# A change to a kernel

A Trainium2 kernel in raw Bass. Each change is traced through the code before it is run; then its result is given, and at the end why.

## The inputs

From the reference program:

~~~python
D_MODEL = 1024
BATCH = 1
SEQ = 512
DEPTH = 1
DEC_BATCH = 8
DEC_SEQ = 4
PAST_LEN = 1024
PAGE_SIZE = 128
GLA_HEADS = 4
GLA_DK = 64
GLA_DV = 128
GLA_GATE_RANK = 16
GLA_TAU = 16.0
GLA_CHUNK = 16
GLA_WIDTH = GLA_HEADS * GLA_DV
NSA_HEADS = 8
NSA_KV_GROUPS = 2
NSA_REP = NSA_HEADS // NSA_KV_GROUPS
NSA_DH = 64
NSA_WIDTH = NSA_HEADS * NSA_DH
KV_WIDTH = NSA_KV_GROUPS * NSA_DH
CMP_STRIDE = 16
CMP_LEN = 2 * CMP_STRIDE
SEL_BLOCK = 64
SEL_PER = SEL_BLOCK // CMP_STRIDE
SEL_TOP_N = 16
WINDOW = 512
Q_BLOCK = 64
D_FF = 2816
CONV_W = 3
RMS_EPS = 1e-6
BIG = 1e30
IN_SIZES = (GLA_HEADS * GLA_DK, GLA_HEADS * GLA_DK, GLA_WIDTH, GLA_GATE_RANK, GLA_WIDTH,
            NSA_WIDTH, KV_WIDTH, KV_WIDTH, KV_WIDTH, KV_WIDTH, KV_WIDTH, KV_WIDTH, 3 * NSA_HEADS)
D_IN = sum(IN_SIZES)
kernel_name = "hymba_gla_nsa_convffn_step"
~~~

The reference program's inputs, by name, type and shape:

~~~text
x_prompt: float32 [1, 512, 1024]
x_sample: float32 [8, 4, 1024]
cache_kv: float32 [1, 80, 128, 4, 2, 64]
cache_win: float32 [1, 8, 512, 2, 2, 64]
state_gla: float32 [1, 8, 4, 64, 128]
state_conv: float32 [1, 8, 2, 2816]
page_table: int32 [8, 8]
c_prompt: float32 [1, 1024]
c_sample: float32 [8, 1024]
norm1: float32 [1, 1024]
norm2: float32 [1, 1024]
w_ada: float32 [1, 1024, 6144]
b_ada: float32 [1, 6144]
w_in: float32 [1, 1024, 2856]
w_gla_a: float32 [1, 16, 256]
b_gla_a: float32 [1, 256]
gla_norm: float32 [1, 512]
q_norm: float32 [1, 64]
kc_norm: float32 [1, 64]
ks_norm: float32 [1, 64]
kw_norm: float32 [1, 64]
w_ck: float32 [1, 32, 64, 64]
w_cv: float32 [1, 32, 64, 64]
nsa_norm: float32 [1, 512]
w_out: float32 [1, 1024, 1024]
w_up: float32 [1, 1024, 2816]
w_gate: float32 [1, 1024, 2816]
conv_w: float32 [1, 3, 2816]
conv_b: float32 [1, 2816]
w_down: float32 [1, 2816, 1024]
~~~

## The kernel

This version passes the check below. Parts that the changes do not touch are left out, as marked.

~~~python
import math
from contextlib import ExitStack
import numpy as np
import concourse.bass as bass
from concourse import mybir
F32 = mybir.dt.float32
I32 = mybir.dt.int32
F32R = mybir.dt.float32r
ALU = mybir.AluOpType
ACT = mybir.ActivationFunctionType
AX = mybir.AxisListType
P = 128
D = 1024
KD = D // P
SEQ = 512
NB = 8
TS = 4
NS = NB * TS
TURNS = 2
SPT = NB // TURNS
PR = SPT * 8 * TS
TOK = SEQ + NS
HALF = TOK // 2
QT = SEQ // P
# ... lines 25 to 28 left out
H = 4
DK = 64
DV = 128
CH = 16
NCH = P // CH
G = 2
R = 4
DH = 64
# ... lines 37 to 46 left out
SEQS = 1 + NB
BAND = 32
# ... lines 49 to 78 left out
def constant_columns():
    at, cols = 0, {}
    for name, width in (("ident", P), ("eps", 1), ("fold", BAND), ("tri", P), ("tri16", P), ("stri", NS), ("stri16", NS),
                        ("seqmask", NB), ("dist", SEQ), ("cbias", QT * G * R * 32), ("cmask", QT * 32),
# ... lines 83 to 89 left out
STATES = EC + NB * 2 * DV
def constants():
# ... lines 92 to 97 left out
    put("ident", np.eye(P))
# ... lines 99 to 108 left out
    b, s = np.arange(NS) // TS, np.arange(NS) % TS
# ... lines 110 to 113 left out
    row, turn_seq = np.arange(PR) % NS, np.arange(PR) // NS
    rs, rt = slope[row // TS][:, None], (row % TS)[:, None]
# ... lines 116 to 118 left out
    seen = (col[None, None] // TS == its) & (col % TS <= rt[:, :, None])
    put("nbias", np.where(seen, rs[:, :, None] * (rt[:, :, None] - col % TS), BIG).reshape(PR, -1))
# ... lines 121 to 123 left out
    g = np.arange(PR) // (R * TS)
    put("group", (g[:, None] == g[None]) & (row[:, None] % TS == row[None] % TS))
    put("seqmask", b[:, None] == np.arange(NB)[None])
# ... lines 127 to 133 left out
        self.eng, self.sem, self.base, self.n, self.i, self.per = eng, sem, 0, 0, None, 0
# ... lines 135 to 138 left out
        at = self.base + self.n
        self.eng.wait_ge(self.sem, at if self.i is None else self.i * self.per + at)
    def link(self, ins):
        self.mark(ins)
        self.settle()
    def enter(self, i, per):
        self.base, self.n, self.i, self.per = self.base + self.n, 0, i, per
# ... lines 146 to 148 left out
def hybrid_layer(nc, A, out, cst):
    scr_gate = nc.dram_tensor("scr_gate", (SPT, G * R, TS, 3, TURNS), F32, kind="Internal").ap()
    with ExitStack() as ctx:
# ... lines 152 to 157 left out
        bank = [twin[n][:, h, :] for n, h in ((0, 0), (0, 1), (1, 0), (1, 1), (2, 0), (3, 0), (3, 1), (2, 1))]
        wide = twin[3]
        span = [b[:, :, :].rearrange("p h n -> p (h n)")[:, 512 - HALF:512 - HALF + TOK] for b in twin]
        shapes = {
# ... lines 162 to 164 left out
            "gr": [P, H, TOK],
# ... lines 166 to 173 left out
        def rounded(ap):
            return bass.AP(tensor=same_place[ap.tensor.name], offset=ap.offset, ap=ap.ap)
# ... lines 176 to 186 left out
        gss = sb("gss", [P, TILES, H + 1])
        table = sb("table", [1, NB * PAGES], I32)
        x = room[:, 14000:14000 + TILES * D].rearrange("p (t d) -> p t d", d=D)
        def at(a, *shape, rows=P):
            n = 1
            for s in shape:
                n *= s
            v = room[0:rows, a:a + n]
            if len(shape) == 2:
                return v.rearrange("p (a b) -> p a b", b=shape[1])
            if len(shape) == 3:
                return v.rearrange("p (a b c) -> p a b c", b=shape[1], c=shape[2])
            return v
        def const(name, rows=P):
            return cs[0:rows, CC[name][0]:CC[name][1]]
# ... lines 202 to 205 left out
        def per_seq(ap):
            return ap.rearrange("p (b t) -> p b t", t=TS) if len(ap.shape) == 2 \
                else ap.rearrange("p k (b t) -> p k b t", t=TS)
        ident, eps = const("ident"), const("eps")
        zf = z[:, :, :].rearrange("p a b -> p (a b)")
        rf = ring[:, :, :].rearrange("p a b -> p (a b)")
        cond, cexp = at(0, P, rows=SEQS * KD), at(1024, P, rows=SEQS * KD)
        frows = qk[0:20, :, :].rearrange("p a b -> p (a b)")[:, 0:DF]
        rows = at(9984, P, rows=74)
        xn, junk = at(4864, TILES, D), at(10112, D)
        kgain = at(13856, 2, DH)
        silu = [at(a, 2, TOK) for a in (10144, 11776)]
        srow = [at(1920 + 512 * n, 512) for n in range(2)]
        garow = at(768, 512)
        arow = [at(n, 512) for n in (1408, 256, 1408, 18608, 12832, 13344)]
        qn = [at(a, G * R * DH) for a in (4096, 4608, 5120, 11808, 12320)]
        sqj = [at(16560 + 512 * n, 512) for n in range(2)]
        gqk = at(3328, 4, TOK)
        gaT = at(5504, TOK, rows=17)
        la, lt = at(6048, TILES, 256), at(7328, TILES, 256)
        bT = at(8608, 2, TOK)
        qe, qg = at(9696, 2, SEQ), at(10720, 2, TOK)
        decay = [at(11808, NCH, P), at(6048, NCH, P)]
        keyc = [at(12832, NCH, P), at(7072, NCH, P)]
        ref = at(8096, 2, QT, NCH)
# ... lines 231 to 237 stand in the diff
        vm = [at(6048, 4, H * DV, rows=NS), at(9696, 4, H * DV, rows=NS)]
        wga = at(11264, 256, rows=17)
        wp = [rf[:, SLOT + 2048 * kv:SLOT + 2048 * (kv + 1)].rearrange("p (j e) -> p j e", j=CST) for kv in range(2)]
        praw = at(12128, 2, G, P)
        hb = at(0, 2 * R, SEQ)
        osq = [hb[:, 2 * r, :] for r in range(R)]
        pt = [[at(4096 + (2 * n + g) * PTW, PTW) for g in range(G)] for n in range(2)]
        cpt = at(10752, G, SEQ)
        kcn, ksq, krs = at(11776, 32), at(11808, 32), at(11840, 32)
        vcr = at(12000, P)
        csc = at(12128, QT, G * R * 32)
        cmn, crs = at(13152, QT * G * R), at(13184, QT * G * R)
        smn, srs, sfac = at(13216, 8), at(13224, 8), at(13232, 8)
        orr = z[:, 3, Z_Q:Z_Q + SEQ]
        ones = at(18432, P)
        sc = [z[:, n, Z_Q:Z_Q + SEQ] for n in range(4)] + [feat[:, n, 0:SEQ] for n in range(4)]
        kpage = [at(14336, 3072), rf[:, 0:3072]]
        kwin = [at(17408, 4, P), at(17920, 4, P), at(18608, 4, P)]
        def key_page(b, n):
# ... lines 257 to 276 left out
        xt, xst = at(8192, QT, D), at(12288, D, rows=NS)
# ... lines 278 to 281 left out
        ys = [at(18352 + n * P, P, rows=NS) for n in range(6)] + [zf[0:NS, 8672 + n * P:8672 + (n + 1) * P] for n in range(2)]
        act = at(0, FT, TOK)
        cv = zf[:, 0:2 * TOK].rearrange("p (a b) -> p a b", a=2)
        cin = zf[:, 1088:1088 + 2 * NB * 6].rearrange("p (a b) -> p a b", a=2)
# ... lines 286 to 306 left out
        def down_tile(s, k):
            c = k // KD
            low, high = down_part(s, c)
            w = slice((k - PARTS[c][0]) * P, (k - PARTS[c][0] + 1) * P)
# ... lines 311 to 327 left out
        ld_s0, vm_ok, sg_out, sg_ok = map(sem, ("ld_s0", "vm_ok", "sg_out", "sg_ok"))
# ... lines 329 to 361 left out
        def pt_home(u):
            r, br, t, g = ATT[u]
            first = pt[br][g][:, t * P:(t + 1) * P]
            return bass.AP(tensor=first.tensor, offset=first.offset, ap=[first.ap[0], [384, t + 1], [1, P]])
# ... lines 366 to 380 left out
        SPLIT = [ROWED[0]] + ROWED[2:]
# ... lines 382 to 424 left out
        def piece_home(p):
# ... lines 426 to 428 left out
            half = slice(w // 3 * 512, (w // 3 + 1) * 512)
            blocks = slice(w // 3 * 32, (w // 3 + 1) * 32)
# ... lines 431 to 449 left out
        def _(sp):
# ... lines 451 to 453 left out
            for name, first, n in (("norm1", 0, 8), ("norm2", 8, 8), ("b_ada", 16, 48), ("gla_norm", 66, 4)):
                sp.dma_start(rows[first:first + n, :],
                             A[name].rearrange("l (k p) -> (l k) p", p=P)).then_inc(ld_rows, 16)
            for name, row in (("kc_norm", 64), ("q_norm", 65)):
                for g in range(G):
                    sp.dma_start(rows[row:row + 1, g * DH:(g + 1) * DH], A[name]).then_inc(ld_rows, 16)
            nsa_rows = A["nsa_norm"].rearrange("l (g r d) -> (l r) g d", g=G, r=R)
            for g in range(G):
                sp.dma_start(rows[70:74, g * DH:(g + 1) * DH], nsa_rows[:, g, :]).then_inc(ld_rows, 16)
# ... lines 463 to 470 left out
            for n, item in enumerate(STREAM):
# ... lines 472 to 491 left out
                if n == 8:
                    sp.dma_start(s0, A["state_gla"].rearrange("l b (p hh) d e -> (l hh d) b p e", p=2)).then_inc(ld_s0, 16)
# ... lines 494 to 515 left out
            def load_keys(b, pages):
# ... lines 517 to 521 left out
                for n, page in enumerate(pages):
# ... lines 523 to 525 left out
                    sp.dma_start(key_page(b, n), cache[bass.ds(page, 1), :, 0:384].rearrange("a p c -> (a p) c")).then_inc(
# ... lines 527 to 535 left out
            for b in range(NB):
                load_keys(b, numbers.pop(b))
                if b < 2 or 3 <= b < NB - 2:
# ... lines 539 to 544 left out
            for n in range(KD):
# ... lines 546 to 555 left out
                col = slice(n * P, (n + 1) * P)
                sp.dma_start(slot[:, 0:H, :], w_out[0:H * DV, col].rearrange(
                    "(k p) n -> p k n", p=P)).then_inc(ld_w[s], 16)
                for g in range(G):
                    sp.dma_start(slot[g * DH:(g + 1) * DH, H:KD, :],
                                 w_out[H * DV + g * R * DH:H * DV + (g + 1) * R * DH, col].rearrange(
# ... lines 562 to 580 left out
            def store_result(n):
                sp.wait_ge(res_ok[n % 2], 2 * (n // 2) + 2)
                col = slice(n * P, (n + 1) * P)
# ... lines 584 to 597 left out
            sp.wait_ge(st_gate, 16 * NB)
# ... lines 599 to 603 left out
        def _(pool):
# ... lines 605 to 608 left out
            pool.dma_start(win_s[0, :, 0:WIN - TS].rearrange("b k a g d -> b (k a g d)"),
                           A["cache_win"][0, :, TS:WIN].rearrange("b k a g d -> b (k a g d)")).then_inc(st, 16)
# ... lines 611 to 619 left out
            for b in range(NB // 2):
                pool.tensor_scalar(vm[0][:, b, :], z[0:NS, QT, 0:H * DV], const("seqmask", NS)[:, b:b + 1], None,
                                   ALU.mult).then_inc(vm_ok, 1)
            pool.wait_ge(sg_out, 2)
            for b in range(NB // 2):
                pool.tensor_scalar(vm[1][:, b, :], z[0:NS, QT, 0:H * DV],
                                   const("seqmask", NS)[:, NB // 2 + b:NB // 2 + b + 1], None,
                                   ALU.mult).then_inc(vm_ok, 1)
            pool.wait_ge(o_ok, 2 * QT)
            pool.dma_start(out[6].rearrange("l b (p hh) d e -> (l b hh d) p e", p=2), S).then_inc(st_gla, 16)
            pool.wait_ge(gla_over, 1)
            pool.dma_start(out[7].rearrange("l b (p hh) d e -> (l hh d) b p e", p=2), s0).then_inc(st_gla, 16)
# ... lines 632 to 640 left out
            for b in range(NB):
                pool.dma_start(scr_gate[b % SPT, :, :, :, b // SPT].rearrange("h t j -> t j h"),
                               gates[b * TS:(b + 1) * TS, QT, :].rearrange("t (j h) -> t j h", j=3)).then_inc(st_gate, 16)
# ... lines 644 to 649 left out
            for b in range(NB):
                pool.dma_start(win_s[0, b, WIN - TS:WIN].rearrange("t a g d -> t (a g d)"),
                               z[b * TS:(b + 1) * TS, QT, Z_KW:Z_NG]).then_inc(st, 16)
            pool.wait_ge(st_gate, 16 * NB)
# ... lines 654 to 656 left out
            for t in range(TILES):
                m = ROWS[t]
                og = z[0:m, t, 0:512].rearrange("p (h d) -> p h d", d=DV)
                pool.tensor_tensor(og, og, spread(gss[0:m, t, 0:H], DV), ALU.mult).then_inc(hb_ok, 1)
# ... lines 661 to 665 left out
            for u in range(TURNS):
                ahead = [value_pages(SPT * u + s) for s in range(3)]
                for s in range(SPT):
# ... lines 669 to 680 left out
                    for n, page in enumerate(pages):
                        pool.dma_start(vpage[s][:, n, :],
                                       cache[bass.ds(page, 1), :, 384:512].rearrange("a p c -> (a p) c")).then_inc(ld_v, 16)
# ... lines 684 to 687 left out
            for n in range(KD):
                pool.wait_ge(w_high_ok, n + 1)
                pool.tensor_tensor(rounded(w_low[n % 2]), w_raw[n % 2], high_part(w_high[n % 2]), ALU.subtract).then_inc(w_split, 1)
                if n >= 3:
                    if n > 3:
                        pool.wait_ge(vm_ok, NB + n - 3)
                    square_sum(n - 2)
            pool.wait_ge(vm_ok, NB + KD - 3)
# ... lines 696 to 702 left out
            for s in range(2):
                pool.wait_ge(y_ok[s], H)
            src, dst = per_seq(hT[:, :, SEQ:TOK]), per_seq(feat[:, :, SEQ:TOK])
            pool.tensor_tensor(dst, src, spread(gain[:, :, 1:SEQS], TS), ALU.mult).then_inc(vm_ok, 1)
            pool.wait_ge(mx_act, TILES + 4 + KD)
            pool.wait_ge(vm_ok, NB + KD - 1)
            pool.tensor_tensor(feat[:, :, SEQ:TOK], feat[:, :, SEQ:TOK], among(hrs[:, SEQ:TOK], KD), ALU.mult).then_inc(vm_ok, 1)
            pool.wait_ge(vm_ok, NB + KD)
            pool.tensor_tensor(dst, dst, spread(mod[:, 3 * KD:4 * KD, 1:SEQS], TS), ALU.add).then_inc(vm_ok, 1)
# ... lines 712 to 719 left out
        def _(pe):
            def flip(dst, src, n=P):
                return pe.transpose(dst, src, ident[0:n, 0:n])
            pe.wait_ge(ld_const, 16)
            pe.wait_ge(ld_rows, 16 * 10)
            flip(bank[0][:, 0:74], rows, 74).then_inc(cols_t, 1)
            pe.wait_ge(cexp_ok, 2)
            flip(bank[1][:, 0:KD * SEQS], cexp, KD * SEQS).then_inc(cT_t, 1)
            def norm_columns(turn, first, last):
                for k in range(first, last):
# ... lines 730 to 733 left out
                    for t in range(QT):
                        ins = flip(norm_bank(k)[:, t * P:(t + 1) * P], xn[:, t, k * P:(k + 1) * P])
                    ins.then_inc(xn_t, 1)
            def norm_transposes(turn):
                pe.wait_ge(xn_ok, TILES * (turn + 1))
                norm_columns(turn, 0, 5)
                for k in range(KD):
                    last = flip(bank[6][:, k * NS:(k + 1) * NS], xn[0:NS, QT, k * P:(k + 1) * P], NS)
                last.then_inc(xn_t, 1)
            def ada_group(m):
# ... lines 744 to 751 left out
                for k in range(KD):
                    band = slice((k % 4) * BAND, (k % 4 + 1) * BAND)
                    last = pe.matmul(ada_bank(m)[band, :], cT[:, k, :], w[:, k, :],
                                     start=(k < 4), stop=(k >= 4), skip_group_check=True)
# ... lines 756 to 762 left out
            def unit_product(u):
# ... lines 764 to 777 left out
                elif kind == "t":
                    i, rows_ = SPLIT.index(n), slice(dst[1] * P, (dst[1] + 1) * P)
                    out_ = b[:, 0:width]
                    def low_weights(stop):
                        pe.wait_ge(u_split, i + 1)
                        for k in range(KD):
                            ins = pe.matmul(out_, rounded(qk[:, k, rows_]), rounded(w_in_raw(n, k)),
                                            start=False, stop=(stop and k == KD - 1))
                        return ins
                    def low_features(stop):
                        for k in range(KD):
                            pe.wait_ge(fl_ok, k + 1)
                            ins = pe.matmul(out_, rounded(feat[:, k, rows_]), rounded(w_in_high(n, k)),
                                            start=False, stop=(stop and k == KD - 1))
                        return ins
                    for k in range(KD):
                        pe.wait_ge(fh_ok, k + 1)
                        pe.wait_ge(u_high_ok, KD // 2 * i + k // 2 + 1)
                        pe.matmul(out_, rounded(qk[:, k, rows_]), rounded(w_in_high(n, k)), start=(k == 0), stop=False)
                    low_features(False)
                    last = low_weights(True)
                elif dst[0] == "gqk":
                    i, cols_ = SPLIT.index(n), slice(c0, c0 + width)
# ... lines 801 to 816 left out
            def sample_rows(r):
# ... lines 818 to 825 left out
                for k in range(KD):
                    band = slice((k % 4) * BAND, (k % 4 + 1) * BAND)
                    last = pe.matmul(bank[ROW_BANK[r]][band, 0:item[2] - c0], feat[:, k, SEQ:TOK], w[:, k, c0:item[2]],
                                     start=(k < 4), stop=(k >= 4), skip_group_check=True)
                last.then_inc(sr_out, 1)
            def gate_rows():
                n = ROWED[1]
                w = stream_slot(n)[:, 0:KD * 528].rearrange("p (k n) -> p k n", k=KD)
                for k in range(KD):
                    band = slice((k % 4) * BAND, (k % 4 + 1) * BAND)
                    last = pe.matmul(bank[4][band, :], w[:, k, 0:BAND], feat[:, k, 0:SEQ],
                                     start=(k < 4), stop=(k >= 4), skip_group_check=True)
# ... lines 838 to 856 left out
            for u in range(EARLY):
# ... lines 858 to 863 left out
                if u == 2:
                    pe.wait_ge(samp_ok, 1)
                    pe.wait_ge(ld_frows, 48)
                    for f in range(FT):
                        last = flip(bank[7][:, f * 20:(f + 1) * 20], frows[:, f * P:(f + 1) * P], 20)
# ... lines 869 to 894 left out
            unit_product(EARLY + 1)
            sample_rows(4)
            ada_group(4)
            pe.wait_ge(lag_ok, 2)
            for p in range(2):
                for t in range(QT):
                    pe.matmul(bank[4 + p][:, t * P:(t + 1) * P], la[:, t, p * P:(p + 1) * P], const("tri16"),
                              start=True, stop=True)
                last = pe.matmul(bank[6][:, p * NS:(p + 1) * NS], la[0:NS, QT, p * P:(p + 1) * P],
                                 const("stri16", NS), start=True, stop=True)
            last.then_inc(b_out, 1)
            unit_product(EARLY + 2)
            unit_product(EARLY + 3)
            ada_flip(4)
            pe.wait_ge(sr_ok, 6)
            ada_group(5)
            pe.wait_ge(glaq_ok, 1)
            for step in range(2 * QT):
                t, p, u = step // 2, step % 2, step % 2
                pe.wait_ge(keyc_ok, step + 1)
# ... lines 915 to 921 stand in the diff
                    ada_flip(5)
                    ada_group(6)
                if step == 6:
                    ada_flip(6)
                    pe.wait_ge(sr_ok, 7)
                    ada_group(7)
                unit_product(EARLY + 4 + step)
                if step == 4:
                    pe.wait_ge(mod_ok, 6)
                    sample_rows(5)
                pe.wait_ge(att_ok, step + 1)
                if step >= 1:
                    pe.wait_ge(o_ok, step)
                for hh in range(2):
                    part, head = slice(hh * DK, (hh + 1) * DK), 2 * p + hh
                    v = z[:, t, head * DV:(head + 1) * DV]
                    dst = bank[6 + hh][:, 0:P]
                    pe.matmul(dst, att[:, u, hh, :], v, start=True, stop=(t == 0))
                    if t:
                        pe.matmul(dst, qg[part, p, t * P:(t + 1) * P], S[part, p, :], start=False, stop=True)
                for hh in range(2):
                    part, head = slice(hh * DK, (hh + 1) * DK), 2 * p + hh
                    last = pe.matmul(bank[6][part, 2 * P:3 * P], kdT[:, u, part],
                                     z[:, t, head * DV:(head + 1) * DV], start=True, stop=True)
                last.then_inc(o_out, 1)
            for h in range(H):
                p, part = h // 2, slice((h % 2) * DK, (h % 2 + 1) * DK)
                pe.matmul(bank[4 + h % 2][0:NS, p * NS:(p + 1) * NS], kes[part, p, :], qg[part, p, SEQ:TOK],
                          start=True, stop=True)
            pe.wait_ge(o_ok, 2 * QT)
            for p in range(2):
                last = flip(bank[6][0:NS, p * P:(p + 1) * P], kds[:, p, :])
            last.then_inc(sg_out, 1)
# ... lines 955 to 978 stand in the diff
                pe.wait_ge(vm_ok, NB // 2 * (half + 1))
                if half:
                    pe.wait_ge(sg_ok, 4)
                for h in range(H):
                    p, part = h // 2, slice((h % 2) * DK, (h % 2 + 1) * DK)
                    last = pe.matmul(bank[4 + 2 * half + p][part, :], kdsT[:, p, part],
                                     vm[half][:, :, h * DV:(h + 1) * DV], start=True, stop=True)
                last.then_inc(sg_out, 1)
            pe.wait_ge(unit_act, 15)
            pe.wait_ge(unit_dve, 14)
            pe.wait_ge(mod_ok, 8)
            for j, (c, b) in enumerate(((Z_KC, 1), (Z_VC, 3))):
                for t in range(QT):
                    last = flip(bank[b][:, t * P:(t + 1) * P], z[:, t, c:c + P])
                last.then_inc(k_t, 1)
            ada_flip(8)
            pe.wait_ge(gla_over, 1)
            pe.wait_ge(qn_ok, TILES)
            for r in range(R):
                for t in range(QT):
                    last = flip(bank[4 + r][:, t * P:(t + 1) * P], qn[t][:, r * P:(r + 1) * P])
                last.then_inc(q_t, 1)
            for r in range(R):
                last = flip(bank[0][:, r * NS:(r + 1) * NS], qn[QT][0:NS, r * P:(r + 1) * P], NS)
            last.then_inc(q_t, 1)
            def compress(dst, kv, keys, first=0, last=CST):
                for j in range(first, last):
                    for g in range(G):
                        part = slice(g * DH, (g + 1) * DH)
                        ins = pe.matmul(dst(g), wp[kv][part, j, :], keys(part, j),
                                        start=(j == 0), stop=(j == CST - 1), skip_group_check=True)
                return ins
            def fold(dst, raw):
                for h in range(2):
                    for g in range(G):
                        ins = pe.matmul(dst(slice(g * DH, (g + 1) * DH)), ident[:, h * DH:(h + 1) * DH], raw(g, h),
                                        start=(h == 0), stop=(h == 1), skip_group_check=True)
# ... lines 1016 to 1018 left out
            def compressed(kv, b):
                for j in range(CST):
                    for g in range(G):
                        part, band_ = slice(g * DH, (g + 1) * DH), slice(j % 4 * BAND, (j % 4 + 1) * BAND)
                        ins = pe.matmul(bank[b + g][band_, 0:P], kT[part, kv, j:j + CST * 31 + 1:CST], wp[kv][part, j, :],
                                        start=(j < 4), stop=(j >= CST - 4), skip_group_check=True)
                ins.then_inc(cmp_pe, 1)
            def selected_columns(c, b):
                for t in range(QT):
                    last = flip(bank[b][:, t * P:(t + 1) * P], z[:, t, c:c + P])
# ... lines 1029 to 1034 left out
            for h in range(2):
                for g in range(G):
                    last = pe.matmul(bank[4][g * DH:(g + 1) * DH, 0:NCP], praw[:, 0, g, h * DH:(h + 1) * DH],
                                     const("fold")[:, h:h + NCP], start=(h == 0), stop=(h == 1), skip_group_check=True)
            last.then_inc(cmp_pe, 1)
            for g in range(G):
                for h in range(2):
                    for r in range(R):
                        last = pe.matmul(bank[7][r * 32:r * 32 + 32 - h, g * DH:(g + 1) * DH],
                                         const("fold")[:, h:32], praw[:, 1, g, h * DH:(h + 1) * DH],
                                         start=(h == 0), stop=(h == 1), skip_group_check=True)
# ... lines 1046 to 1054 left out
            for j, c in enumerate((Z_KS, Z_KW)):
                last = flip(bank[0][:, j * NS:(j + 1) * NS], z[0:NS, QT, c:c + P], NS)
            last.then_inc(k_t, 1)
            pe.wait_ge(cmp_dve, 4)
            for r in range(R):
                for g in range(G):
                    part = slice(g * DH, (g + 1) * DH)
                    last = pe.matmul(bank[4 + g][r * 32:(r + 1) * 32, :], kcn[part, :], qT[part, r, 0:SEQ],
                                     start=True, stop=True, skip_group_check=True)
            last.then_inc(cs_out, 1)
            pe.wait_ge(cpt_ok, 2)
            for g in range(G):
                for t in range(QT):
                    last = flip(bank[4 + g][:, t * P:(t + 1) * P], cpt[:, g, t * P:(t + 1) * P])
            last.then_inc(cs_out, 1)
            def block_turns():
                pe.wait_ge(cp_ok, 1)
                for g in range(G):
                    for t in range(QT):
                        last = flip(bank[6 + g][:, t * P:(t + 1) * P], csc[:, t, g * P:(g + 1) * P])
# ... lines 1075 to 1083 left out
            def weights(n):
                for u in (2 * n, 2 * n + 1):
# ... lines 1086 to 1089 left out
                    for k in range(t + 1):
                        last = flip(bank[4 + u % 2][:, k * P:(k + 1) * P], sc[u % 8][:, k * P:(k + 1) * P])
                    last.then_inc(t_out, 1)
            def block_values(r):
                if r >= 2:
                    pe.wait_ge(osq_ok, r - 1)
                for g in range(G):
                    pe.matmul(bank[6 + r % 2][g * DH:(g + 1) * DH, :], vcr[r * 32:(r + 1) * 32, g * DH:(g + 1) * DH],
                              cpt[r * 32:(r + 1) * 32, g, :], start=True, stop=False, skip_group_check=True)
            def values(r, br):
# ... lines 1100 to 1103 left out
                for k in range(QT):
                    for g in range(G):
                        last = pe.matmul(bank[6 + r % 2][g * DH:(g + 1) * DH, k * P:SEQ],
                                         z[:, k, v0 + g * DH:v0 + (g + 1) * DH],
                                         pt[br][g][:, k * 384 + k * P:k * 384 + SEQ],
                                         start=False, stop=(br == 1 and k == QT - 1), skip_group_check=True)
# ... lines 1110 to 1137 left out
            for k, n in enumerate((2, 3, 5, 6)):
                for t in range(QT):
                    last = flip(bank[n][:, t * P:(t + 1) * P], z[:, t, k * P:(k + 1) * P])
                last.then_inc(mg_t, 1)
            pe.wait_ge(mx_ok, 2)
            for k in range(H):
                last = flip(bank[7][:, k * NS:(k + 1) * NS], z[0:NS, QT, k * P:(k + 1) * P], NS)
            last.then_inc(mg_t, 1)
            def piece(p):
# ... lines 1147 to 1159 left out
                for n in range(4):
                    src = kwin[slot][:, n, :] if w == 6 else key_page(q, h * 4 + n)[:, w % 3 * P:(w % 3 + 1) * P]
                    last = flip(bank[b][:, n * P:(n + 1) * P], src)
                last.then_inc(dt_out, 1)
            def x_flips(k):
                if k in (2, 3):
                    pe.wait_ge(dt_act, TURNED + k - 1)
                if k < KD:
                    for t in range(QT):
                        last = flip(x_turned(k)[:, t * P:(t + 1) * P], xt[:, t, k * P:(k + 1) * P])
                else:
                    for c in range(KD):
                        last = flip(x_turned(k)[:, c * NS:(c + 1) * NS], xst[:, c * P:(c + 1) * P], NS)
                last.then_inc(dt_out, 1)
            def band(s):
                return slice(s * NS, (s + 1) * NS)
            def sample_turn(u, following):
# ... lines 1177 to 1186 left out
                else:
                    pe.wait_ge(mx_ok, H)
# ... lines 1189 to 1196 left out
                blocks = [lambda part, j: dTc[0][part, j], lambda part, j: dTc[1][part, j]]
# ... lines 1198 to 1203 left out
                fold(lambda part: bank[4][part, 0:SPT * NCS].rearrange("p (s n) -> p s n", s=SPT),
# ... lines 1205 to 1210 left out
                if not following:
                    flip(bank[0][:, 0:P], dacc[:, 0:P]).then_inc(mx_t, 1)
# ... lines 1213 to 1221 left out
                fold(lambda part: bank[3][part, 0:SPT * NCS].rearrange("p (s n) -> p s n", s=SPT),
# ... lines 1223 to 1229 left out
                for s in range(SPT):
                    last = flip(bank[2][0:NCS, s * P:(s + 1) * P], dvT[:, s, :])
                last.then_inc(da_pe, 1)
                pe.wait_ge(da_act, u * 4 + 3)
                for k in range(8):
                    flip(wide[:, k // 4, (k % 4) * PR:(k % 4 + 1) * PR], dsel[:, k * P:(k + 1) * P], PR)
                for k, src in enumerate((dsel[:, PAST:PAST + NS], dwin[:, WIN:WIN + NS], pc)):
                    flip(bank[3][0:src.shape[-1], k * PR:(k + 1) * PR], src, PR)
                pe.wait_ge(da_dve, u * 12 + 10)
                for k in range(4):
                    last = flip(bank[2][:, k * PR:(k + 1) * PR], dwin[:, k * P:(k + 1) * P], PR)
# ... lines 1241 to 1247 left out
                for k in range(8):
                    for s in range(SPT):
                        pe.matmul(bank[7][band(s), 0:P], dpt[:, k, band(s)], vpage[s][:, k, :],
                                  start=(k == 0), stop=False, skip_group_check=True)
                for s in range(SPT):
                    pe.matmul(bank[7][band(s), 0:P], dpt[0:NS, 12, band(s)], z[0:NS, QT, Z_VS:Z_VS + P],
                              start=False, stop=True, skip_group_check=True)
                for k in range(4):
                    for s in range(SPT):
                        pe.matmul(bank[7][band(s), P:2 * P], dpt[:, 8 + k, band(s)], vwin[s][:, k, :],
                                  start=(k == 0), stop=False, skip_group_check=True)
                for s in range(SPT):
                    pe.matmul(bank[7][band(s), P:2 * P], dpt[0:NS, 13, band(s)], z[0:NS, QT, Z_VW:Z_VW + P],
                              start=False, stop=True, skip_group_check=True)
                for s in range(SPT):
                    last = pe.matmul(bank[7][band(s), 2 * P:3 * P], dpt[0:NCS, 14, band(s)], dvc[:, s, :],
                                     start=True, stop=True, skip_group_check=True)
# ... lines 1265 to 1271 left out
            flip(bank[2][:, 0:P], dacc[:, P:2 * P]).then_inc(mx_t, 1)
# ... lines 1273 to 1282 left out
            def product(first, n, halfway):
# ... lines 1284 to 1288 left out
                behind(pe, y_ok[s], H * first + n // 2)
                for half in (slice(0, HALF), slice(HALF, TOK)):
                    if half.start:
                        halfway()
                    for k in range(FT if first else KD):
# ... lines 1294 to 1299 left out
                        else:
                            w = slice(k * P, (k + 1) * P)
# ... lines 1302 to 1305 left out
            def result_flips(n):
                s = n % 2
                pe.wait_ge(y_ok[s], H + n // 2 + 1)
                behind(pe, res_ok[s], 2 * (n // 2))
                for t in range(QT):
                    flip(bank[4 + s][:, t * P:(t + 1) * P], hT[:, n, t * P:(t + 1) * P])
                flip(bank[6 + s][0:NS, 0:P], hT[:, n, SEQ:TOK]).then_inc(yt_out, 1)
            def tail_flips(a, b):
                for f in range(a, b):
                    if f == 4 * QT:
                        pe.wait_ge(ut_ok, 2)
                    last = flip(bank[4 + (f // 4) % 4][0:18, (f % 4) * P:(f % 4 + 1) * P], utail[:, f, :])
# ... lines 1318 to 1323 left out
            for src, ready, at_least in ((hacc, vm_ok, NB + KD - 2), (hsq[1], mx_act, TILES + 3 + KD)):
                pe.wait_ge(ready, at_least)
                for half in (slice(0, HALF), slice(HALF, TOK)):
                    last = pe.matmul(span[2][:, half], ones, src[:, half], start=(src is hacc), stop=(src is not hacc),
                                     skip_group_check=True)
# ... lines 1329 to 1332 left out
            halves = [slice(0, HALF), slice(HALF, TOK)]
            def opening_high(k, half):
                for j in range(2):
                    w = slice(k * P, (k + 1) * P)
                    for part, first in ((u_high, k == 0), (u_low, False)):
                        pe.matmul(span[j][:, half], rounded(part[0][j][:, w]), rounded(qk[:, k, half]),
                                  start=first, stop=False, skip_group_check=True)
            def opening_low(k):
                for j in range(2):
                    w = slice(k * P, (k + 1) * P)
                    for half in halves:
                        last = pe.matmul(span[j][:, half], rounded(u_high[0][j][:, w]), rounded(feat[:, k, half]),
                                         start=False, stop=(k == KD - 1), skip_group_check=True)
# ... lines 1346 to 1362 left out
            for n in range(1, FT):
                s = n % 2
                behind(pe, a_ok[s], n // 2)
                for j in range(2):
                    pe.wait_ge(u_split, US + 2 * n + j + 1)
                    for half in halves:
                        for k in range(KD):
                            w = slice(k * P, (k + 1) * P)
# ... lines 1371 to 1385 left out
        def _(act_eng):
# ... lines 1387 to 1452 left out
            for rows_, tiles in ((P, slice(0, QT)), (NS, slice(QT, TILES))):
                v = lt[0:rows_, tiles, :]
                steps.link(a.activation(v, la[0:rows_, tiles, :], ACT.Abs))
# ... lines 1456 to 1461 left out
            for dst, src, sign in ((qe, qe, 1.0), (qg, bT, 1.0), (kes, tail, -1.0), (kds, kds, 1.0),
                                   (ebl, bT[:, :, P - 1:SEQ:P], 1.0), (efac, efac, 1.0),
                                   (ebs, tail[:, :, TS - 1::TS], 1.0)):
# ... lines 1465 to 1467 left out
            def decays(step):
# ... lines 1469 to 1471 left out
                for c in range(NCH):
                    n = (c + 1) * CH
# ... lines 1474 to 1508 left out
            steps.mark(a.activation(gss[:, 0:QT, 0:H], gss[:, 0:QT, 0:H], ACT.Ln, bias=eps, scale=1.0 / DV))
            steps.link(a.activation(sq[:, :, 0:10], sq[:, :, 0:10], ACT.Ln, bias=eps, scale=1.0 / DH))
            a.activation(gss[:, 0:QT, 0:H], gss[:, 0:QT, 0:H], ACT.Exp, scale=-0.5)
# ... lines 1512 to 1518 left out
            a.wait_ge(sg_ok, 4)
# ... lines 1520 to 1527 left out
            steps.mark(a.activation(gss[0:NS, QT, 0:H], gss[0:NS, QT, 0:H], ACT.Ln, bias=eps[0:NS], scale=1.0 / DV))
            steps.mark(a.activation(knew[:, 0:QT, 0:G], knew[:, 0:QT, 0:G], ACT.Ln, bias=eps, scale=1.0 / DH))
            steps.link(a.activation(knew[0:NS, QT, :], knew[0:NS, QT, :], ACT.Ln, bias=eps[0:NS], scale=1.0 / DH))
            a.activation(gss[0:NS, QT, 0:H], gss[0:NS, QT, 0:H], ACT.Exp, scale=-0.5).then_inc(mx_act, TILES + 1)
# ... lines 1532 to 1627 left out
            def squared(n):
                a.wait_ge(y_ok[n % 2], n // 2 + 1)
                if n >= 2:
                    a.wait_ge(vm_ok, NB + max(n - 2, 1))
# ... lines 1632 to 1655 left out
            for k in range(KD):
                if k == 2:
                    a.wait_ge(vm_ok, NB + KD + 1)
# ... lines 1659 to 1661 left out
            def convolution(n):
# ... lines 1663 to 1668 left out
                steps.mark(a.activation(inp[:, :, 2:6], per_seq(up[:, SEQ:TOK]), ACT.Copy))
# ... lines 1670 to 1701 left out
        def _(v):
# ... lines 1703 to 1724 left out
            def norm(turn):
# ... lines 1726 to 1735 left out
                src = bank[6][:, 0:KD * NS].rearrange("p (k b t) -> p k b t", k=KD, t=TS)
                dst = per_seq(feat[:, :, SEQ:TOK])
                v.tensor_tensor(dst, src, spread(gain[:, :, 1:SEQS], TS), ALU.mult).then_inc(feat_ok, 1)
                v.wait_ge(feat_ok, 6 * turn + 5)
                v.tensor_tensor(dst, dst, spread(mod[:, first:first + KD, 1:SEQS], TS), ALU.add).then_inc(feat_ok, 1)
# ... lines 1741 to 1759 left out
            for n in range(1, EARLY, 2):
# ... lines 1761 to 1767 left out
                if n == 3:
# ... lines 1769 to 1781 left out
                    steps.settle()
                    for p in range(2):
                        steps.mark(v.reciprocal(silu[p], silu[p]))
                    steps.settle()
                    for h in range(H):
                        v.scalar_tensor_tensor(out=gr[:, h, :], in0=gr[:, h, :], scalar=cols[:, 66 + h:67 + h],
                                               in1=silu[h // 2][:, h % 2, :], op0=ALU.mult, op1=ALU.mult)
            v.wait_ge(la_out, 1)
            for j in range(2):
                last = v.tensor_copy(la[:, 2 * j:2 * j + 2, :], bank[4 + j][:, :].rearrange("p (t n) -> p t n", t=2))
            last.then_inc(la_ok, 1)
            v.tensor_copy(la[0:NS, QT, :], bank[6][0:NS, 0:256]).then_inc(la_ok, 1)
            v.wait_ge(la_ok, 2)
            for j, (m, tiles) in enumerate(((P, slice(0, QT)), (NS, slice(QT, TILES)))):
                v.wait_ge(lal_ok, j + 1)
                v.scalar_tensor_tensor(out=la[0:m, tiles, :], in0=la[0:m, tiles, :], scalar=0.0, in1=lt[0:m, tiles, :],
                                       op0=ALU.min, op1=ALU.subtract).then_inc(lag_ok, 1)
            unit_out_of_bank(EARLY + 1)
            ada_row_out(4)
            v.wait_ge(b_out, 1)
# ... lines 1802 to 1807 stand in the diff
                                     bT[:, p, 0:SEQ].rearrange("p (t c s) -> p t c s", c=NCH, s=CH)[:, :, 0:NCH - 1, CH - 1])
            link(last)
            for p in range(2):
                v.tensor_tensor(qe[:, p, :].rearrange("p (c s) -> p c s", s=CH),
                                bT[:, p, 0:SEQ].rearrange("p (c s) -> p c s", s=CH),
                                spread(ref[:, p].rearrange("p t c -> p (t c)"), CH), ALU.subtract)
                tail = per_seq(bT[:, p, SEQ:TOK])
                v.tensor_tensor(per_seq(kds[:, p, :]), spread(tail[:, :, TS - 1], TS), tail, ALU.subtract)
            v.tensor_tensor(efac, bT[:, :, P - 1:SEQ:P], ref[:, :, :, NCH - 1], ALU.subtract).then_inc(dl_ok, 1)
            v.memset(decay[0], 0.0)
            v.memset(decay[1], 0.0)
            v.wait_ge(ex_ok, 1)
            for p in range(2):
                v.scalar_tensor_tensor(out=qe[:, p, :], in0=gqk[:, p, 0:SEQ], scalar=DK ** -0.5, in1=qe[:, p, :],
                                       op0=ALU.mult, op1=ALU.mult)
            v.scalar_tensor_tensor(out=qg, in0=gqk[:, 0:2, :], scalar=DK ** -0.5, in1=qg, op0=ALU.mult, op1=ALU.mult)
            v.tensor_tensor(kes, kes, gqk[:, 2:4, SEQ:TOK], ALU.mult)
            v.tensor_tensor(kds, kds, gqk[:, 2:4, SEQ:TOK], ALU.mult).then_inc(glaq_ok, 1)
            def chunk_keys(step):
                t, p, u = step // 2, step % 2, step % 2
                v.wait_ge(dec_ok, step + 1)
                v.tensor_tensor(keyc[u], decay[u], among(gqk[:, 2 + p, t * P:(t + 1) * P], NCH),
# ... lines 1830 to 1835 left out
            for step in range(2 * QT):
                t, p, u = step // 2, step % 2, step % 2
                v.wait_ge(att_out, step + 1)
                for hh in range(2):
                    v.tensor_tensor(att[:, u, hh, :], bank[4 + hh][:, 0:P], const("tri"), ALU.mult)
                v.tensor_copy(kdT[:, u, :], bank[4][:, 2 * P:3 * P]).then_inc(att_ok, 1)
                if step + 1 < 2 * QT:
                    chunk_keys(step + 1)
                v.wait_ge(o_out, step + 1)
                for hh in range(2):
                    h = 2 * p + hh
                    v.tensor_copy(z[:, t, h * DV:(h + 1) * DV], bank[6 + hh][:, 0:P])
                U = bank[6][:, 2 * P:3 * P]
                if t == 0:
                    v.tensor_scalar(S[:, p, :], U, efac[:, p, t:t + 1], None, ALU.mult).then_inc(o_ok, 1)
                else:
                    link(v.tensor_scalar(utmp, U, efac[:, p, t:t + 1], None, ALU.mult))
                    v.scalar_tensor_tensor(out=S[:, p, :], in0=S[:, p, :], scalar=ebl[:, p, t:t + 1], in1=utmp,
                                           op0=ALU.mult, op1=ALU.add).then_inc(o_ok, 1)
                if step in (1, 6):
                    mod_group(5 if step == 1 else 6)
# ... lines 1857 to 1862 stand in the diff
                                       among(const("stri", NS), 2), ALU.mult)
            last.then_inc(sg_ok, 1)
            v.tensor_copy(kdsT, bank[6][0:NS, 0:2 * P].rearrange("p (h n) -> p h n", h=2)).then_inc(sg_ok, 1)
            def square_sums(job, out_, rows_, *shape):
                v.wait_ge(qsq_ok, job + 1)
                n = math.prod(shape)
                names = "p (a b d) -> p a b d" if len(shape) == 3 else "p (a d) -> p a d"
                sizes = dict(a=shape[0], d=shape[-1])
                src = sqj[job % 2][0:rows_, 0:n].rearrange(names, **sizes)
                v.tensor_reduce(out_, src, AX.X, ALU.add).then_inc(qss_ok, 1)
            for t in range(TILES):
                square_sums(t, sq[0:ROWS[t], t, 0:8], ROWS[t], G * R, DH)
            for t in range(QT):
# ... lines 1876 to 1884 stand in the diff
            v.wait_ge(qrs_ok, 1)
            for t in range(TILES):
                m = ROWS[t]
                src = z[0:m, t, Z_Q:Z_KC].rearrange("p (g r d) -> p g r d", g=G, r=R)
                dst = qn[t][0:m].rearrange("p (r g d) -> p g r d", g=G, r=R)
                rs = sq[0:m, t, 0:8].rearrange("p (g r) -> p g r", g=G)
                v.tensor_tensor(dst, src, spread(rs, DH), ALU.mult).then_inc(qn_ok, 1)
            unit_out_of_bank(EARLY + 13)
            mod_group(7)
            ada_row_out(8)
            v.wait_ge(sg_out, 3)
            v.wait_ge(vm_ok, NB)
            v.tensor_copy(z[0:NS, QT, 0:H * DV], bank[6][0:NS, :]).then_inc(sg_ok, 1)
            for half in range(2):
                v.wait_ge(sg_out, 4 + half)
                for p in range(2):
                    part = s0[:, 4 * half:4 * half + 4, p, :]
                    last = v.tensor_tensor(part, part, bank[4 + 2 * half + p][:, :].rearrange("p (b e) -> p b e", b=4), ALU.add)
            last.then_inc(gla_over, 1)
            v.memset(nss[:, 0:1], 0.0).then_inc(hb_free, 1)
# ... lines 1905 to 1907 left out
            square_sums(LATE_JOBS + 2, gss[0:NS, QT, 0:H], NS, H, DV)
# ... lines 1909 to 2000 left out
            def out_columns(r):
                v.wait_ge(pv_out, 2 * r + 2)
                v.tensor_scalar(feat[:, H + r, 0:SEQ], bank[6 + r % 2][:, :], cols[:, 70 + r:71 + r], None,
# ... lines 2004 to 2021 left out
            for r in range(R):
                v.tensor_tensor(feat[:, H + r, 0:SEQ], feat[:, H + r, 0:SEQ], orr, ALU.mult).then_inc(mx_ok, 1)
            v.wait_ge(mg_t, 5)
            v.tensor_tensor(feat[:, 0:H, SEQ:TOK], bank[7][:, 0:H * NS].rearrange("p (k n) -> p k n", k=H),
# ... lines 2026 to 2029 left out
            def queries(u):
                for g in range(G):
                    part = slice(g * DH, (g + 1) * DH)
                    first = SEQ + u * SPT * TS
                    last = v.tensor_copy(qbd[part, :, g, :].rearrange("p s (r t) -> p s r t", r=R),
                                         qT[part, :, first:first + SPT * TS].rearrange("p r (s t) -> p s r t", s=SPT))
# ... lines 2036 to 2039 left out
            def raw_output(u):
                for g in range(G):
                    part, first = slice(g * DH, (g + 1) * DH), SEQ + u * SPT * TS
                    src = bank[2 * u][part, 0:P].rearrange("p (s g r t) -> p s g r t", s=SPT, g=G, r=R)[:, :, g, :, :]
                    last = v.tensor_copy(feat[part, H:KD, first:first + SPT * TS].rearrange("p r (s t) -> p s r t", s=SPT), src)
                return last
            def sample_turn(u, following):
# ... lines 2047 to 2066 left out
                own = const("nbias", PR)[:, u * NS:(u + 1) * NS]
                v.tensor_tensor(dsel[:, PAST:PAST + NS], bank[4][0:PR, 64:96], own, ALU.add)
                link(v.tensor_tensor(dwin[:, WIN:WIN + NS], bank[4][0:PR, 96:128], own, ALU.add))
# ... lines 2070 to 2129 left out
            v.tensor_tensor(sqs, feat[:, H:KD, SEQ:TOK], feat[:, H:KD, SEQ:TOK], ALU.mult).then_inc(mxq_ok, 1)
            link(v.tensor_tensor(feat[:, H:KD, SEQ:TOK], feat[:, H:KD, SEQ:TOK], spread(cols[:, 66 + H:66 + KD], NS), ALU.mult))
            v.wait_ge(mx_act, TILES + 3)
            v.tensor_tensor(feat[:, H:KD, SEQ:TOK], feat[:, H:KD, SEQ:TOK], among(ors, R), ALU.mult).then_inc(mx_ok, 2)
            def residual(first, n):
                s = n % 2
                v.wait_ge(y_out, KD * first + n + 1)
                behind(v, y_ok[1 - s], H * first + (n + 1) // 2)
                m = mod[:, (2 + 3 * first) * KD + n, :]
                steps.mark(v.tensor_tensor(per_seq(stmp[first]), per_seq(span[s][:, SEQ:TOK]), spread(m[:, 1:SEQS], TS), ALU.mult))
# ... lines 2140 to 2165 left out
            for n in range(FT):
# ... lines 2167 to 2170 left out
                c, cs_ = cv[:, s, 0:SEQ], per_seq(cv[:, s, SEQ:TOK])
# ... lines 2172 to 2201 left out
_OUTS = [(1, SEQ, D), (NB, TS, D), (1, 1, SEQ, 4, G, DH), (1, NB, TS, 4, G, DH), (1, 1, WIN, 2, G, DH),
         (1, NB, WIN, 2, G, DH), (1, 1, H, DK, DV), (1, NB, H, DK, DV), (1, 1, 2, DF), (1, NB, 2, DF)]
# ... lines 2204 to 2218 left out
~~~

## The check

Each version is built for the chip and then run in the instruction-level simulator with its race detector on. The run must end, and the outputs must be finite and agree with the reference within bounds. A version can fail by a data race, a semaphore race, a deadlock, NaN or inf, wrong values, a read of memory that it has not written, or a refusal by the build. The simulator fills memory that was never written with NaN and refuses most reads of bytes that still belong to an earlier tile.

## Change 1, to the kernel above

~~~diff
--- before.py
+++ after.py
@@ -231,7 +231,8 @@
         kes, kds = at(8160, 2, NS), at(8224, 2, NS)
         ebl, efac, ebs = at(8288, 2, QT), at(8296, 2, QT), at(8304, 2, NB)
         knew = at(18576, TILES, 4)
-        oTs, attS = at(8320, H, NS), at(8448, H, NS, rows=NS)
+        ob, attS = at(8320, DV), at(8448, H, NS, rows=NS)
+        own = at(12832, 2, NB, NS)
         S = at(0, 2, DV)
         att, kdT, kdsT, utmp = at(256, 2, 2, P), at(768, 2, P), at(1024, 2, P, rows=NS), at(1280, DV)
         s0 = cs[:, EC:EC + NB * 2 * DV].rearrange("p (b q e) -> p b q e", b=NB, q=2)
@@ -915,7 +916,8 @@
                 for c in range(NCH):
                     for hh in range(2):
                         part = slice(hh * DK, (hh + 1) * DK)
-                        pe.matmul(bank[4 + hh][:, c * CH:(c + 1) * CH], keyc[u][part, c, :],
+                        seen = (c + 1) * CH
+                        pe.matmul(bank[4 + hh][0:seen, c * CH:(c + 1) * CH], keyc[u][part, c, 0:seen],
                                   qe[part, p, t * P + c * CH:t * P + (c + 1) * CH], start=True, stop=True)
                 flip(bank[4][:, 2 * P:3 * P], keyc[u][:, NCH - 1, :]).then_inc(att_out, 1)
                 if step == 1:
@@ -955,24 +957,22 @@
             unit_product(EARLY + 12)
             pe.wait_ge(sg_ok, 2)
             pe.wait_ge(ld_s0, 16)
-            for p in range(2):
-                for hh in range(2):
-                    h = 2 * p + hh
-                    pe.matmul(bank[4 + hh][:, p * NS:(p + 1) * NS], z[0:NS, QT, h * DV:(h + 1) * DV], attS[:, h, :],
-                              start=True, stop=False, skip_group_check=True)
-                for b in range(NB):
-                    for hh in range(2):
-                        part = slice(hh * DK, (hh + 1) * DK)
-                        last = pe.matmul(bank[4 + hh][:, p * NS + b * TS:p * NS + (b + 1) * TS], s0[part, b, p, :],
-                                         qg[part, p, SEQ + b * TS:SEQ + (b + 1) * TS],
-                                         start=False, stop=(b == NB - 1), skip_group_check=True)
+            for h in range(H):
+                pe.matmul(bank[4][h * NS:(h + 1) * NS, 0:DV], attS[:, h, :], z[0:NS, QT, h * DV:(h + 1) * DV],
+                          start=True, stop=False, skip_group_check=True)
+            for b in range(NB):
+                for h in range(H):
+                    part = slice(h % 2 * DK, (h % 2 + 1) * DK)
+                    last = pe.matmul(bank[4][h * NS:(h + 1) * NS, 0:DV], own[part, h // 2, b, :], s0[part, b, h // 2, :],
+                                     start=False, stop=(b == NB - 1), skip_group_check=True)
             last.then_inc(sg_out, 1)
             unit_product(EARLY + 13)
             ada_flip(7)
             ada_group(8)
             pe.wait_ge(sg_ok, 3)
             for h in range(H):
-                last = flip(bank[6][0:NS, h * P:(h + 1) * P], oTs[:, h, :])
+                rows_ = slice(h * NS, (h + 1) * NS)
+                last = pe.matmul(bank[6][0:NS, h * DV:(h + 1) * DV], ident[:, rows_], ob, start=True, stop=True)
             last.then_inc(sg_out, 1)
             unit_product(EARLY + 14)
             for half in range(2):
@@ -1802,6 +1802,8 @@
             for p in range(2):
                 v.tensor_copy(bT[:, p, 0:SEQ], bank[4 + p][:, :])
             link(v.tensor_copy(bT[:, :, SEQ:TOK], bank[6][:, 0:2 * NS].rearrange("p (j n) -> p j n", j=2)))
+            for p in range(2):
+                v.memset(bank[4 + p][:, 0:P], 0.0)
             link(v.memset(ref, 0.0))
             for p in range(2):
                 last = v.tensor_copy(ref[:, p, :, 1:NCH],
@@ -1857,6 +1859,10 @@
                     ada_row_out(6 if step == 1 else 7)
                 if step % 2:
                     unit_out_of_bank(EARLY + 4 + step)
+            link(v.memset(own[:, :, :, :], 0.0))
+            first = own[:, :, 0, 0:TS]
+            v.tensor_copy(bass.AP(tensor=first.tensor, offset=first.offset, ap=[first.ap[0], [NB * NS, 2], [NS + TS, NB], [1, TS]]),
+                          per_seq(qg[:, :, SEQ:TOK]))
             v.wait_ge(sg_out, 1)
             for hh in range(2):
                 last = v.tensor_tensor(attS[:, hh::2, :], bank[4 + hh][0:NS, 0:2 * NS].rearrange("p (h n) -> p h n", h=2),
@@ -1876,9 +1882,7 @@
                 square_sums(TILES + t, gss[:, t, 0:H], P, H, DV)
             square_sums(TILES + QT, sq[:, 0:QT, 8:10], P, QT, G, DH)
             v.wait_ge(sg_out, 2)
-            for hh in range(2):
-                last = v.tensor_copy(oTs[:, hh::2, :], bank[4 + hh][:, 0:2 * NS].rearrange("p (h n) -> p h n", h=2))
-            last.then_inc(sg_ok, 1)
+            v.tensor_copy(ob, bank[4][:, 0:DV]).then_inc(sg_ok, 1)
             v.wait_ge(ld_s0, 16)
             for p in range(2):
                 link(v.tensor_tensor(s0[:, :, p, :], s0[:, :, p, :], spread(ebs[:, p, :], DV), ALU.mult))
~~~

### Trace

1. Hunks in order.
 - Names: `oTs` (8320, 128 wide) becomes `ob` at 8320..8448, and new `own` takes 2·8·32 = 512 floats, 12832..13344.
 - PE chunk loop: output becomes `bank[4 + hh][0:seen, ...]` with weights `keyc[u][part, c, 0:seen]`.
 - PE sample product: four heads in `bank[4][h*NS:(h+1)*NS, 0:DV]`, with `attS` and `own` as weights.
 - PE flips of `oTs` become matmuls of `ident[:, rows_]` with `ob` into bank 6.
 - DVE: memset of banks 4 and 5, columns 0:128, before the `ref` memset.
 - DVE: memset and fill of `own` before `v.wait_ge(sg_out, 1)`.
 - DVE: a single copy into `ob` replaces two copies into `oTs`.

2. Chunk loop values. c=0 gives seen=16 and writes [0:16, 0:16]; c=3 gives 64 and writes [0:64, 48:64]; c=7 gives 128. DVE still reads all of `bank[4 + hh][:, 0:P]` times `const("tri")`. Is an unwritten element harmful? For chunk c the skipped key rows are those ≥ (c+1)·16, all later than every query in the chunk. The old code computed them too and masked them; `tri`, by its name the causal mask, is taken to be zero there. A zero mask still needs written, finite data. The memset supplies zeros, and any later product left in those columns is finite. Rows within `seen` carry the same products as before.

3. Order of that memset. Step 0 on the PE waits `keyc_ok` ≥ 1, raised by DVE work after `dl_ok` and `glaq_ok`, and issued after the memsets. The memsets carry no increment of their own. The Trainium skill's VectorE page states that the next op does not start until the pipe empties, with a warning that this is not a visibility fence for a closely following read. Here `link(v.memset(ref, 0.0))`, a settle and many later ops separate memset from reader. The memset also follows the `bT` copies that read those banks on the same engine. Could `unit_product(EARLY + 2)` or `ada_group(5)` write banks 4 or 5 meanwhile? Their bank choice is left out. The printed lines show no such write, and DVE was already reading these banks at that point.

4. Legality in the loop. Stationary [64, seen], moving [64, 16], fp32 output at partition 0, row start 0 or 64. The two `hh` row tiles keep separate banks 4 and 5. Each `start=True` clears bits only, not data, so earlier columns and the memset zeros survive. Nothing accumulates there.

5. `own` placement. It lies over the first half of `keyc[0]` (12832..13856). The last reader is step 6, including `flip(bank[4][:, 2 * P:3 * P], keyc[u][:, NCH - 1, :])`. DVE reaches the memset after `v.wait_ge(o_out, 8)`, and matmuls complete in program order, so step 6 is finished. `keyc[1]` at 7072, `decay[0]` ending at 12832 and `qn[4]` ending at 12832 do not touch it.

6. `arow[4]` is also 12832. Could a row out of `ada_row_out(7)` (step 6 on DVE) sit there until `ada_flip(7)`, which the PE issues after the sample product? Then `own` would overwrite it. The index from m to `arow` is left out, so this stays open. `arow[1]` at 256 covers `att`, so m=7 cannot live there, but 1408 and 18608 remain possible. `ada_row_out(8)`, if it uses 12832, is issued after `v.wait_ge(sg_out, 2)`, when `own` has been read.

7. `own` contents. The AP steps are 256 per p, 36 per b, 1 per t: address 256p + 32b + 4b + t, which is `own[:, p, b, 4b + t]`. First: 0. Middle p=0, b=3, t=0: 108 = 96 + 12. Last p=1, b=7, t=3: 256+224+28+3 = 511, the final element. The source `per_seq(qg[:, :, SEQ:TOK])` is [P, 2, 8, 4], matching. The rest is zero by the memset, and `link` settles between memset and fill. `qg` is still intact: Pool writes `vm[1]` over it only after `sg_out` ≥ 2.

8. PE waits. `pe.wait_ge(sg_ok, 2)` needs both the `attS` and the `kdsT` increments, issued after the `own` fill. Both sit on later compute instructions of the same engine, so the fill is done when they complete. `ld_s0` is waited for. `s0` is scaled by DVE only after `sg_out` 2. Bank 4 held the `kes` product and bank 6 the `kds` flip; both are read before `sg_ok` 2.

9. Sample arithmetic. For head h, `attS[:, h, :]` [32 keys, 32 tokens] times `z[0:NS, QT, h*DV...]` gives [token, e] at partitions 32h. Then for b=0..7, `own[part, h // 2, b, :]` [64, 32] times `s0[part, b, h // 2, :]` [64, 128] adds zero except in tokens 4b..4b+3. This equals the old sum, transposed. Each `start=True` clears bits in quadrant h only, so the four groups stay independent; all four starts precede the accumulations.

10. Row tiles in one bank. h=0 uses rows 0..63 and h=1 rows 64..127, both into bank 4, where the old code used 4 and 5. The PSUM page warns that different row tiles may not use one bank at once, and reports the measured error for one bank × quadrant. Here h=0..3 write quadrants 0..3, so different heads never share a quadrant. Within quadrant 1, `attS` (rows 0..31) precedes `own` (rows 64..127), with attS h=2, attS h=3 and own h=0 between. The removed code had a row-0 then row-64 pair in bank 5 with only one matmul between. Vendor wording is per bank, so a residual doubt remains; the measurement stands on quadrants.

11. Way out. `ob` copies [128, 128] from bank 4, all written, then raises `sg_ok` to 3: one increment as before. `ident[:, 32h:32h+32]` with `ob` yields out[n, e] = ob[32h+n, e] in bank 6 columns 128h..., matching the later copy into `z[0:NS, QT, 0:H*DV]`. Bank 4 is rewritten for half 0 only after the PE passed `sg_ok` ≥ 3.

12. Names. `own` inside DVE's `sample_turn` is local there. `first` becomes a local of the DVE body; `queries` and `raw_output` bind theirs, while `norm`'s binding is in left-out lines.

13. Forecast: shapes, masks, waits and counts hold. The riskiest new access is `own` over `keyc[0]`, closed by `v.wait_ge(o_out, step + 1)` at step 7. The `arow` index and the shared bank of two row tiles remain as lesser doubts; neither is shown to fail, so a pass is expected.

Verdict before the run: it passes the check (chance of passing: 73 in 100).

### Result

The version passed the check. It also gave the right result on a Trainium2 chip.

## Why change 1 passed

A near version failed with a data race:

~~~text
PsumBankConflict: PSUM bank conflict (core 0): PE WRITE(bank56) and the earlier PE WRITE(bank56) both use PSUM bank 7, partitions 0-31, and nothing orders them: the earlier instruction is PE instruction #994 and engine PE is only synchronized with PE instructions through #957. PSUM collision: two Tensor Engine matmuls from different row tiles (stationary operands at SBUF partitions 0 and 32, tiling mode 32x32) write the same PSUM bank quadrant (partitions 0-31 and 0-31) without ordering. The PE array runs different row tiles of one tiling mode concurrently; on trn2 this is NRT error 1004 (PSUM_COLLISION) at 4 or more fp32 columns per matmul and silently wrong sums at 1-2 columns.
[cut]
~~~

From that version to this one:

~~~diff
--- before.py
+++ after.py
@@ -973,5 +973,5 @@
             for h in range(H):
                 rows_ = slice(h * NS, (h + 1) * NS)
-                last = pe.matmul(bank[6][0:NS, h * DV:(h + 1) * DV], ident[rows_, rows_], ob[rows_, :], start=True, stop=True)
+                last = pe.matmul(bank[6][0:NS, h * DV:(h + 1) * DV], ident[:, rows_], ob, start=True, stop=True)
             last.then_inc(sg_out, 1)
             unit_product(EARLY + 14)
~~~

The easiest place to break is the way out of the sample product. The four matmuls into `bank[6][0:NS, h * DV:(h + 1) * DV]` all write partitions 0-31 of one PSUM bank, in different columns. The line that keeps them right is `pe.matmul(bank[6][0:NS, h * DV:(h + 1) * DV], ident[:, rows_], ob, start=True, stop=True)`. Both operands span all 128 partitions, so every head uses the full height of the array and there is only one row tile.

The values hold as well. Column 32h+n of `ident` is zero except in row 32h+n, so out[n] is `ob` row 32h+n. The other 127 rows add zeros, because `v.tensor_copy(ob, bank[4][:, 0:DV])` fills all 128 rows with written data.

The near version differs only in this matmul, with `ident[rows_, rows_]` and `ob[rows_, :]`. Its operands start at partitions 0, 32, 64 and 96. The message names starts 0 and 32 in mode 32x32, hence heads 0 and 1. Its "bank 7" is likely `bank[6]`, whose entry is (3, 1).

The rule comes from the message and the PSUM page: different row tiles of one tiling mode run concurrently, and may not write one bank quadrant unordered. Each of these matmuls has 128 columns, above the 4 at which the message gives error 1004. The near version on a chip: not run.

The trace in hindsight. The forecast was right. 

Step 10 came nearest: it applied the row-tile rule, but only to the accumulation in bank 4. Step 11 checked the four `ident` matmuls for values and counts. It did not say that their full 128-row operands are what prevents a collision in bank 6. Step 13 then ranked `own` over `keyc[0]` as the riskiest access, so the place where the near version broke was passed without its reason.

The result settles two doubts for this kernel: the shared bank 4 in step 10, where the simulator passed it and the chip gave the right result, and the `arow` overlap of step 6. Steps 3, 6 and 12 rested partly on left-out lines.

To carry over. When small matmuls are packed into one PSUM bank, check for each pair the start partition of the stationary operand and the tiling mode against the output quadrant: operands sliced to 32 rows at different starts, in one tiling mode, must not write the same quadrant unordered, while full 128-row operands form a single row tile.
